# A change to a kernel

A Trainium2 kernel in raw Bass. Each change is traced through the code before it is run; then its result is given, and at the end why.

## The inputs

From the reference program:

~~~python
D_MODEL = 1024
BATCH = 1
SEQ = 1024
DEPTH = 1
D_ATT = D_MODEL // 2
D_SSM = D_MODEL - D_ATT
HEAD_DIM = 64
ATT_HEADS = D_ATT // HEAD_DIM
ATT_KV_HEADS = 2
GQA = ATT_HEADS // ATT_KV_HEADS
KV_DIM = ATT_KV_HEADS * HEAD_DIM
L_CMP = 32
CMP_STRIDE = 16
L_SLC = 64
TOP_N = 8
WIN = 256
QBLK = 128
FORCE_SCORE = 1.0e4
NEG_INF = -1.0e30
SSM_HEAD_DIM = 64
SSM_HEADS = D_SSM // SSM_HEAD_DIM
SSM_GROUPS = 2
HEADS_PER_GROUP = SSM_HEADS // SSM_GROUPS
D_STATE = 128
CONV_W = 4
SSD_CHUNK = 128
D_CONV = D_SSM + 2 * SSM_GROUPS * D_STATE
N_EGROUPS = 4
EXPERTS_PER_GROUP = 4
N_EXPERTS = N_EGROUPS * EXPERTS_PER_GROUP
TOP_K_INNER = 2
D_EXPERT = 256
SPLIT_SIZES = (D_ATT, KV_DIM, KV_DIM, KV_DIM, KV_DIM, KV_DIM, KV_DIM, ATT_HEADS * 3, D_SSM, D_CONV, SSM_HEADS)
D_IN = sum(SPLIT_SIZES)
EPS = 1e-6
kernel_name = "nsa_ssd_hymba_hiermoe_trunk"
~~~

The reference program's inputs, by name, type and shape:

~~~text
x: float32 [1, 1024, 1024]
attn_norm_w: float32 [1, 1024]
w_in: float32 [1, 1024, 2848]
q_norm_w: float32 [1, 64]
k_norm_w: float32 [1, 3, 64]
cmp_pe: float32 [1, 2, 32, 64]
cmp_w1: float32 [1, 2, 2048, 64]
cmp_w2: float32 [1, 2, 64, 64]
attn_out_norm_w: float32 [1, 512]
conv_w: float32 [1, 4, 1024]
conv_b: float32 [1, 1024]
dt_bias: float32 [1, 8]
A_log: float32 [1, 8]
D_skip: float32 [1, 8]
ssm_norm_w: float32 [1, 512]
w_out: float32 [1, 1024, 1024]
ffn_norm_w: float32 [1, 1024]
router_g_w: float32 [1, 1024, 4]
router_g_b: float32 [1, 4]
router_e_w: float32 [1, 1024, 16]
router_e_b: float32 [1, 16]
w_gate: float32 [1, 16, 1024, 256]
w_up: float32 [1, 16, 1024, 256]
w_down: float32 [1, 16, 256, 1024]
~~~

## The kernel

This version passes the check below. Parts that the changes do not touch are left out, as marked.

~~~python
from collections import namedtuple
from contextlib import ExitStack
import concourse.bass as bass
from concourse import mybir
F32 = mybir.dt.float32
BF16 = mybir.dt.bfloat16
I32 = mybir.dt.int32
ACT = mybir.ActivationFunctionType
ALU = mybir.AluOpType
AX = mybir.AxisListType
P = 128
D = 1024
S = 1024
NT = S // P
KD = D // P
HD = 64
NH = 8
NG = 2
GQ = NH // NG
BANK = 512
N_CMP = 63
N_BLK = 16
# ... lines 23 to 26 left out
D_CONV = 1024
N_STATE = 128
SH = 8
# ... lines 30 to 33 left out
N_EXP = 16
# ... lines 35 to 39 left out
NGATE = 24
# ... lines 41 to 44 left out
COL_Q = 0
COL_KV = 512
COL_GATE = COL_KV + 6 * 128
COL_Z = COL_GATE + NGATE
COL_X = COL_Z + D_SSM
COL_DT = COL_X + D_CONV
D_IN = COL_DT + SH
KVB = 256 + NGATE + SH
Z_HEAD = 4
def shape_constants():
# ... lines 55 to 60 left out
    def key_rows(pos, live):
        hot = (pos[None] // HD == np.arange(N_BLK)[:, None]).astype(np.float32)
        sel = hot * live
# ... lines 64 to 90 left out
    rows = np.stack([valid & ~forced, np.where(forced, 1.0e4, np.where(valid, 0.0, -1.0))]).astype(np.float32)
# ... lines 92 to 102 left out
class Names:
    def __init__(self, nc, stack):
        self.nc, self.stack = nc, stack
    def sb(self, name, shape, dt=F32):
        return self.stack.enter_context(self.nc.sbuf_tensor(name, shape, dt))
    def ps(self, name, shape, dt=F32):
        return self.stack.enter_context(self.nc.psum_tensor(name, shape, dt))
    def sem(self, name):
        return self.stack.enter_context(self.nc.semaphore(name))
class Order:
    def __init__(self, engine, sem):
        self.engine, self.sem, self.n = engine, sem, 0
    def mark(self, ins):
        self.n += 1
        ins.then_inc(self.sem, 1)
    def wait(self):
        self.engine.wait_ge(self.sem, self.n)
    def done(self, ins):
        self.mark(ins)
        self.wait()
def build(nc, A, C, out, last="merge"):
# ... lines 124 to 126 left out
        M = {}
# ... lines 128 to 135 left out
    M["ident"] = sb("ident", [P, P])
# ... lines 137 to 141 left out
    M["qkT"] = sb("qkT", [HD, 4])
# ... lines 143 to 146 left out
    M["gate_dt"] = sb("gate_dt", [P, NT, 32])
    M["big_u"] = sb("big_u", [P, KD * S])
    M["big_w"] = sb("big_w", [P, 2 * KD * BANK])
    ring = sb("ring_gate_up", [P, 3 * 4096 + NT * (S + 3)])
# ... lines 151 to 163 left out
    M["misc"] = sb("misc", [P, 3 * 1024])
    M["ones"] = sb("ones", [P, P])[:, :]
    M["ffn_rows"] = sb("ffn_rows", [P, D])[:, :]
    M["ps"] = N.ps("ps", [P, 8, BANK])
# ... lines 168 to 199 left out
        M[name] = view if dt == F32 else view.bitcast(dt)
# ... lines 201 to 227 left out
def transpose_queries(nc, M, u, half):
    c, g = u // NG, u % NG
    dst = M["Q"][0:HD, u % 4, :].rearrange("p (h q) -> p h q", h=GQ)
    src = M["qn"][:, c, g * GQ * HD:(g + 1) * GQ * HD].rearrange("p (h d) -> p h d", h=GQ)
    for i in (2 * half, 2 * half + 1):
        for j in range(HD // 32):
            last = nc.vector.transpose(dst[j * 32:(j + 1) * 32, :, i * 32:(i + 1) * 32],
                                       src[i * 32:(i + 1) * 32, :, j * 32:(j + 1) * 32])
    return last
def project(nc, N, M, A, C, out):
    sem = N.sem
# ... lines 239 to 250 stand in the diff
    ss_q, rs_q = small[:, 16:80], small[:, 80:144]
    ss_k, rs_k = small[:, 144:176], small[:, 176:208]
# ... lines 253 to 259 stand in the diff
    t_full = sem("transposes_full")
    t_free = sem("transposes_evacuated")
    m_full = sem("product_full")
    q_ready = sem("q_normed")
    m_free_act = sem("product_copied")
    vec_full, vec_done = sem("vectors_transposed"), sem("vectors_copied")
    sq_ready, ss_ready, rs_ready = sem("squares_ready"), sem("square_sums_ready"), sem("rstd_ready")
    kn_ready = sem("k_normed")
    conv_in, conv_out, conv_silu = sem("conv_in_ready"), sem("conv_sum_ready"), sem("conv_silu_done")
    ord_act, ord_dve, ord_pool = sem("scalar_order1"), sem("vector_order1"), sem("pool_order1")
    pads = sem("pads_set")
# ... lines 271 to 274 left out
    kvcT = M["kvcT"]
    cols_of = lambda v: slice(v * HD, (v + 1) * HD)
    hid = M["hid"][:, 0:NG * 64].rearrange("p (g n) -> p g n", g=NG)
    w2 = M["cmp_w2"][:, 0:HD]
    k_nat = M["sel_tmp"][0:N_CMP, 0:P].rearrange("p (g d) -> p g d", g=NG)
# ... lines 280 to 297 stand in the diff
        lo, hi = x_weights(p)
# ... lines 299 to 313 stand in the diff
            def load_x(c):
# ... lines 315 to 334 stand in the diff
                    sp.dma_start(v, w_in[:, 4 * i:4 * i + 4, col:col + 2 * P]).then_inc(s_wx[p], 16)
            load_x(0)
            sp.dma_start(ident[:, :], C["ident"]).then_inc(s_const, 16)
# ... lines 338 to 341 left out
            sp.dma_start(r[48:52, :], A["attn_out_norm_w"].rearrange("a (m p) -> (a m) p", p=P)).then_inc(s_rows, 16)
            sp.dma_start(r[52:56, :], A["ssm_norm_w"].rearrange("a (m p) -> (a m) p", p=P)).then_inc(s_rows, 16)
# ... lines 344 to 374 stand in the diff
            vc = M["v_cmp"].rearrange("p (g n) -> p g n", g=NG)
# ... lines 376 to 380 left out
            sp.dma_start(M["before"], C["before"].partition_broadcast(P)).then_inc(s_small, 16)
            sp.wait_ge(q_zeroed, 1)
            for u in range(4):
                sp.dma_start(M["Q"][ROW_SLOPE:ROW_SLOPE + 1, u, :],
                             C["slope_row"][:, (u % NG) * BANK:(u % NG + 1) * BANK]).then_inc(s_slopes, 16)
# ... lines 386 to 391 left out
        def _(pe):
            state = {"t": 0, "m": 0}
            def t_bank(n_ops):
                t = state["t"]
                if t >= 4:
                    pe.wait_ge(t_free, t - 3)
                state["t"] += 1
# ... lines 399 to 408 stand in the diff
                pe.wait_ge(xn_ready, c + 1)
                for j in range(2):
                    b = t_bank(4)
                    for i in range(4):
# ... lines 413 to 444 stand in the diff
                    pe.wait_ge(x_added, 3 * p)
                elif n in (2, 4, 5):
                    pe.wait_ge(x_copied, 4 * p + {2: 1, 4: 2, 5: 3}[n])
                elif n == 3:
# ... lines 449 to 458 stand in the diff
                last.then_inc(x_full, 1)
            pe.wait_ge(s_const, 16)
            pe.wait_ge(s_rows, 8 * 16)
            nc.tensor.transpose(ps[:, 4, 0:64], M["vec_rows"][:, :], ident[0:64, 0:64])
# ... lines 463 to 505 stand in the diff
                    pe.wait_ge(s_cmp, 48)
                    pe.wait_ge(c_read, 1)
                    for l in range(16):
                        for v in range(2):
                            nc.tensor.matmul(ps[cols_of(v), 1, 0:NG * N_CMP].rearrange("e (g n) -> e g n", g=NG),
                                             M["cmp_w1"][:, v, l, :],
                                             kvcT[:, 2 * v:2 * v + 2, 2 * l:2 * l + CSTR * (N_CMP - 1) + 1:CSTR],
# ... lines 513 to 532 left out
        def _(act):
            o = Order(act, ord_act)
            nc.scalar.preload_act_table_set("natural_log_exp_and_others")
            def rstd(ss, rs, n):
                o.done(nc.scalar.activation(rs, ss, ACT.Ln, scale=1.0 / n, bias=M["eps"][:, 0:1]))
                return nc.scalar.activation(rs, rs, ACT.Exp, scale=-0.5)
            def x_stats(c):
# ... lines 540 to 564 stand in the diff
            x_stats(1)
# ... lines 566 to 598 stand in the diff
                    act.wait_ge(c_read, 2)
                    nc.scalar.activation(hid[:, :, 0:N_CMP], ps[:, 1, 0:NG * N_CMP].rearrange("e (g n) -> e g n", g=NG),
                                         ACT.Silu, bias=M["pe_bias"][:, 0:1]).then_inc(c_hid, 1)
                if c == 2:
                    nc.scalar.preload_act_table_set("natural_log_exp_and_others")
                    act.wait_ge(c_read, 3)
                    nc.scalar.activation(k_sq, ps[0:N_CMP, 0, 0:P], ACT.Square).then_inc(c_sq, 1)
# ... lines 606 to 608 left out
        @block.gpsimd
# ... lines 610 to 627 stand in the diff
                nc.gpsimd.tensor_tensor(s2, s1, a11, sub).then_inc(x_sums, 1)
                nc.gpsimd.tensor_tensor(s3, a11, a21, sub).then_inc(x_sums, 1)
# ... lines 630 to 649 stand in the diff
        def _(dve):
            o = Order(dve, ord_dve)
            V_ATT, V_CONVW, V_CONVB = M["V_ATT"], M["V_CONVW"], M["V_CONVB"]
            state = {"t": 0}
# ... lines 654 to 660 stand in the diff
                dve.wait_ge(t_full, state["t"])
                return (state["t"] - 1) % 4
            def evacuate_u(c):
                for j in range(2):
                    b = next_t()
                    nc.vector.tensor_tensor(uT[:, 4 * j:4 * j + 4, c * P:(c + 1) * P],
# ... lines 667 to 681 stand in the diff
            o.done(nc.vector.tensor_scalar(qkT[:, 0:1], qkT[:, 0:1], HD ** -0.5, None, ALU.mult))
            nc.vector.tensor_scalar(qkT[:, 1:4], qkT[:, 1:4], qkT[:, 0:1], None, ALU.mult).then_inc(vec_done, 1)
            dve.wait_ge(vec_done, 1)
            normalise_x(0)
            for c in range(NT):
# ... lines 687 to 736 stand in the diff
                if m >= 2:
# ... lines 738 to 740 left out
                o.done(nc.vector.tensor_scalar(a, conv[:, m, 3:3 + S], w(3), vecT[:, V_CONVB + m:V_CONVB + m + 1],
# ... lines 742 to 744 left out
                nc.vector.scalar_tensor_tensor(a, conv[:, m, 0:S], w(0), a, ALU.mult, ALU.add).then_inc(conv_out, 1)
# ... lines 746 to 763 left out
            nc.vector.tensor_reduce(ss_c, k_sq.rearrange("p (g d) -> p g d", g=NG), AX.X, ALU.add).then_inc(c_ss, 1)
# ... lines 765 to 773 left out
CMP, WIN, SEL = range(3)
# ... lines 775 to 788 left out
def attend(nc, N, M, A, C, out, next_tensor, next_vector):
    sem = N.sem
    ps, ident, identb, Q, qn = M["ps"], M["ident"], M["identb"], M["Q"], M["qn"]
# ... lines 792 to 797 left out
    uT = M["big_u"][:, :].rearrange("p (k t) -> p k t", k=KD)
    w_z = M["big_w"][:, KD * BANK:].rearrange("p (k n) -> p k n", k=KD)
# ... lines 800 to 810 left out
    before = M["before"].rearrange("p (j i) -> p j i", j=N_BLK)
# ... lines 812 to 867 left out
    piece_at, done = {}, 0
# ... lines 869 to 885 left out
    def tensor(pe):
# ... lines 887 to 891 left out
        def scores(j):
# ... lines 893 to 904 left out
            for i, h in enumerate(heads):
# ... lines 906 to 913 left out
                for part in range(0, len(blocks), 4):
                    inner = blocks[part:part + 4]
                    bank = 2 * (j % 2) + (i if len(heads) > 1 else part // 4)
# ... lines 917 to 921 left out
                    far = br == WIN and inner[0] == c - 2
# ... lines 923 to 931 left out
        def transposes(j):
            pe.wait_ge(exp_done, j + 1)
            at = 0
            for k, blocks in enumerate(banks_of(j)):
                bank = transpose_bank(weights_use[banks_before[j] + k])
# ... lines 937 to 985 left out
    def scalar(act):
# ... lines 987 to 1010 left out
        def copy_weights(j):
            if j >= 2:
                act.wait_ge(pv_done, j - 1)
            for k, blocks in enumerate(banks_of(j)):
                act.wait_ge(wT_full, banks_before[j] + k + 1)
                n, w, use = blocks[0][3], len(blocks) * P, banks_before[j] + k
                nc.scalar.activation(weightsT(j)[0:n, k * BANK:k * BANK + w], ps[0:n, 4 + weights_use[use] % 2, 0:w],
                                     ACT.Copy).then_inc(wT_done[k], 1)
# ... lines 1019 to 1130 left out
                    o.done(nc.vector.tensor_tensor(part(0), M["gate_dt"][:, :, NGATE:],
                                                   head_rows[:, 0, :].unsqueeze(1).broadcast_to([P, NT, SH]), ALU.add))
# ... lines 1133 to 1153 left out
    sem = N.sem
    ps, ident, identb, conv, z, tri = M["ps"], M["ident"], M["identb"], M["conv"], M["z"], M["tri"]
# ... lines 1156 to 1165 left out
    junk = M["misc"][:, 2048:2048 + 256]
# ... lines 1167 to 1199 left out
        tok = slice(3 + c * P, 3 + (c + 1) * P)
# ... lines 1201 to 1307 left out
        rows = M["head_rows"]
# ... lines 1309 to 1374 left out
    sem = N.sem
    ps = M["ps"]
# ... lines 1377 to 1385 left out
    ring_gu, ring_d = M["ring_gu"], M["ring_d"]
# ... lines 1387 to 1396 left out
    ident = M["ident"]
# ... lines 1398 to 1403 left out
        last = engine.value_load(M["last_slot"], min_val=PAIRS // P, max_val=SLOTS - 1)
# ... lines 1405 to 1410 left out
        s_w = M["s_expert"]
# ... lines 1412 to 1593 left out
    sem = N.sem
    ps, ident = M["ps"], M["ident"]
# ... lines 1596 to 1614 left out
    before = before_.rearrange("p (j i) -> p j i", j=N_BLK)
# ... lines 1616 to 1633 left out
    (B11, B12), (B21, B22) = M["w_quarter"]
    T1, T2, T4 = M["w_sum"]
    T3 = B12
    PAIRS_T, N_PROD = NT // 2, 7
# ... lines 1638 to 1642 left out
        _, a12, a21, _ = quarters(p)
        rows = [o_att[:, 2 * p + i, :].rearrange("p (k t) -> p k t", k=4) for i in range(2)]
# ... lines 1645 to 1661 left out
    junk, ffn_rows = M["misc"][:, 2048:2048 + D], M["ffn_rows"]
# ... lines 1663 to 1668 left out
    o_full, h_added, rs_ready, hn_ready = sem("out_products"), sem("h_additions"), sem("h_rstd_ready"), sem("hn_ready")
# ... lines 1670 to 1677 left out
    w_in, w_full = sem("weight_operands"), sem("weight_table_full")
# ... lines 1679 to 1766 left out
            def product(p, n, k0=0, k1=4):
                a, b, c = sum_banks(p)
                a11, a12, _, a22 = quarters(p)
                s1, s2, s3, s4 = cat_sums(p)
                bank, left, right, starts = [(a, a11, B11, True), (b, a12, B21, True), (a, s2, T2, False), (c, s1, T1, True),
                                             (a, s3, T3, False), (c, s4, B22, False), (a, a22, T4, False)][n]
                if k0 == 0:
                    read = [None, 6, 1, 7, 3, 4, 5][n]
                    if p == 1 and n in (0, 1, 3):
                        pe.wait_ge(h_added, (3, 2, None, 4)[n])
                    elif n in (1, 3):
                        pe.wait_ge(h_added, so_far(p - 1) + read)
                    elif n >= 2:
                        pe.wait_ge(h_added, so_far(p) + read)
                    if n >= 2:
                        pe.wait_ge(summed, 4 * (p - 1) + [2, 1, 3, 4, 1][n - 2])
                        if p == 1:
                            pe.wait_ge(M["w_out_sums"], [2, 1, 3, 1, 4][n - 2])
                for k in range(k0, k1):
                    last = nc.tensor.matmul(ps[:, bank, :], left[:, k, :], right[:, k, :], start=(k == 0 and starts),
                                            stop=(k == 3), skip_group_check=True)
                if k1 == 4:
                    last.then_inc(o_full, 1)
# ... lines 1790 to 2228 left out
~~~

## The check

Each version is built for the chip and then run in the instruction-level simulator with its race detector on. The run must end, and the outputs must be finite and agree with the reference within bounds. A version can fail by a data race, a semaphore race, a deadlock, NaN or inf, wrong values, a read of memory that it has not written, or a refusal by the build. The simulator fills memory that was never written with NaN and refuses most reads of bytes that still belong to an earlier tile.

## Change 1, to the kernel above

~~~diff
--- before.py
+++ after.py
@@ -239,12 +239,12 @@
     x_in = M["misc"][:, 0:2048].rearrange("p (b n) -> p b n", b=2)
     xn1 = M["misc"][:, 2048:3072]
     uT = M["big_u"][:, :].rearrange("p (k t) -> p k t", k=KD)
-    wbuf = M["big_w"][:, :].rearrange("p (b k n) -> p b k n", b=2, k=KD)
     conv, z, qn = M["conv"], M["z"], M["qn"]
-    square = conv[:, 6, 3:3 + BANK]
-    junk = conv[:, 7, 3:3 + D]
+    z_rows = z[:, :, :].rearrange("p c n -> p (c n)")
     kc_nat = M["o_att"]
-    ks_nat = conv[:, 5, 3:3 + 256]
+    junk = z_rows[:, 0:D]
+    square = [z_rows[:, D:D + BANK], xn1[:, 0:BANK]]
+    ks_nat = [z_rows[:, 1536:1792], xn1[:, 512:768]]
     acc = M["misc"][:, 0:2048].rearrange("p (b n) -> p b n", b=2)
     small = M["small"]
     ss_x, rs_x = small[:, 0:8], small[:, 8:16]
@@ -253,7 +253,7 @@
     ps, ident, vecT, qkT = M["ps"], M["ident"], M["vecT"], M["qkT"]
     s_const, s_rows = sem("const_loaded"), sem("rows_loaded")
     s_x = [sem("x_loaded0"), sem("x_loaded1")]
-    s_w = [sem("w_loaded0"), sem("w_loaded1")]
+    s_wb, s_wq, s_wa, s_wz = sem("w_window_loaded"), sem("w_q_loaded"), sem("w_keys_loaded"), sem("w_z_loaded")
     s_krows = sem("key_rows_loaded")
     x_stat = sem("x_rstd_ready")
     xn_ready = sem("xn_ready")
@@ -280,18 +280,35 @@
     k_sq = M["sel_tmp"][0:N_CMP, P:2 * P]
     ss_c, rs_c = small[0:N_CMP, 208:210], small[0:N_CMP, 210:212]
     w_in = A["w_in"][0].rearrange("(k p) n -> p k n", p=P)
-    Q_, KVA, KVB, Z_ = range(4)
-    T_X, T_KV = 2 * NT, 2 * NT
-    N_PAIR, N_PROD = KD // 2, 7
-    w_of_pair = [[conv[:, 2 + i, 3:3 + D] for i in range(2)]] + \
+    turns = [("x", 0), ("x", 0)]
+    for c in range(NT):
+        turns += ([("x", c + 1)] * 2 if c + 1 < NT else []) + ([("window", c - 1)] if c else [])
+    turns += [("window", NT - 1)]
+    key_tiles = [c for p in range(NT // 2) for c in (p + NT // 2, p)]
+    for c in key_tiles:
+        turns += [("cmp", c), ("sel", c)]
+    def turn(kind, c):
+        return max(i + 1 for i, t in enumerate(turns) if t == (kind, c))
+    LAST_X, LAST_TURN = turn("x", NT - 1), len(turns)
+    N_TOK, N_PROD = NT // 2, 7
+    N_PAIR = N_TOK + KD // 2
+    conv_rows = M["ring_gu"][:, 3 * 4096:]
+    w_window = M["big_w"][:, KD * BANK:KD * BANK + KD * 288].rearrange("p (k n) -> p k n", k=KD)
+    w_q = M["big_w"][:, 0:KD * BANK].rearrange("p (k n) -> p k n", k=KD)
+    w_key = conv_rows[:, 0:KD * BANK].rearrange("p (k n) -> p k n", k=KD)
+    w_z = M["big_w"][:, KD * BANK:].rearrange("p (k n) -> p k n", k=KD)
+    w_of_pair = [[conv[:, 4 + i, 3:3 + D] for i in range(2)]] + \
         [[M["big_w"][:, (2 * b + i) * D:(2 * b + i + 1) * D] for i in range(2)] for b in (0, 1, 0)]
     x_weights = lambda p: [v.rearrange("p (k n) -> p k n", k=4) for v in w_of_pair[p]]
     u_half = [[uT[:, 4 * i:4 * i + 4, j * BANK:(j + 1) * BANK] for j in range(2)] for i in range(2)]
     (B11, B12), (B21, B22) = u_half
     halves = lambda v: [v[:, i * 2048:(i + 1) * 2048].rearrange("p (k n) -> p k n", k=4) for i in range(2)]
     T1, T2 = halves(M["big_w"][:, KD * BANK:])
-    T3, T4 = halves(z[:, :, :].rearrange("p c n -> p (c n)"))
-    sums_even = xn1
+    T4, T3 = halves(z_rows)
+    quarter = lambda v: v.rearrange("p (k n) -> p k n", k=4)
+    Q1, Q2, Q3 = quarter(conv_rows[:, 4108:6156]), quarter(conv_rows[:, 6162:8210]), w_key[:, 0:4, :]
+    Q4 = quarter(M["misc"][:, 0:2048])
+    sums_even = {0: conv[:, 6, 3:3 + D], 2: xn1}
     sums_odd = M["o_att"][:, :, :].rearrange("p c n -> p (c n)")[:, 3064:3064 + D]
     x_banks = lambda p: [(4, 5, 6), (5, 6, 4), (6, 4, 5)][p % 3]
     def w_quarters(p):
@@ -299,15 +316,15 @@
         return lo[:, :, 0:P], hi[:, :, 0:P], lo[:, :, P:2 * P], hi[:, :, P:2 * P]
     def w_sums(p):
         _, a12, a21, _ = w_quarters(p)
-        rows = sums_odd if p % 2 else sums_even
+        rows = sums_odd if p % 2 else sums_even[p]
         s1, s2 = (rows[:, i * BANK:(i + 1) * BANK].rearrange("p (k n) -> p k n", k=4) for i in range(2))
         return s1, s2, a21, a12
     def conv_half(m, half):
         return conv[:, m, 3 + half * BANK:3 + (half + 1) * BANK]
-    s_wx = [sem(f"x_weights_loaded{p}") for p in range(N_PAIR)]
-    u_sums, x_sums = sem("u_sums"), sem("x_weight_sums")
+    s_wx = [sem(f"x_weights_loaded{p}") for p in range(KD // 2)]
+    u_sums, q_sums, x_sums = sem("u_sums"), sem("q_weight_sums"), sem("x_weight_sums")
     x_full, x_copied, x_added = sem("x_products"), sem("x_sums_copied"), sem("x_sums_added")
-    z_bank = lambda c: (7, 5, 6, 4)[c]
+    z_bank = lambda c: (7, 6, 4, 5)[c]
     with nc.Block() as block:
         @block.sync
         def _(sp):
@@ -315,20 +332,8 @@
                 if c >= 2:
                     sp.wait_ge(xn_ready, c - 1)
                 sp.dma_start(x_in[:, c % 2, :], A["x"][0, c * P:(c + 1) * P, :]).then_inc(s_x[c % 2], 16)
-            def load_w(n):
-                b = n % 2
-                if n == KVB:
-                    sp.wait_ge(m_full, NT)
-                    sp.dma_start(wbuf[:, b, :, 0:280],
-                                 w_in[:, :, COL_KV + 512:COL_Z]).then_inc(s_w[b], 16)
-                    sp.dma_start(wbuf[:, b, :, 280:288], w_in[:, :, COL_DT:D_IN]).then_inc(s_w[b], 16)
-                    return
-                if n == Z_:
-                    sp.wait_ge(x_full, N_PROD * (N_PAIR - 1) + 4)
-                col = {Q_: COL_Q, KVA: COL_KV, Z_: COL_Z}[n]
-                for h in range(2):
-                    sp.dma_start(wbuf[:, b, 4 * h:4 * h + 4, :],
-                                 w_in[:, 4 * h:4 * h + 4, col:col + BANK]).then_inc(s_w[b], 16)
+            def load_half(dst, col, h, loaded):
+                sp.dma_start(dst[:, 4 * h:4 * h + 4, :], w_in[:, 4 * h:4 * h + 4, col:col + BANK]).then_inc(loaded, 16)
             def load_x_weights(p):
                 col = COL_X + 2 * p * P
                 for i, v in enumerate(x_weights(p)):
@@ -344,31 +349,40 @@
             sp.dma_start(r[56:64, :], A["ffn_norm_w"].rearrange("a (m p) -> (a m) p", p=P)).then_inc(s_rows, 16)
             sp.dma_start(M["qk_rows"][0:1, :], A["q_norm_w"]).then_inc(s_rows, 16)
             sp.dma_start(M["qk_rows"][1:4, :], A["k_norm_w"][0]).then_inc(s_rows, 16)
+            sp.dma_start(w_window[:, :, 280:288], w_in[:, :, COL_DT:D_IN]).then_inc(s_wb, 16)
+            for h in range(2):
+                sp.dma_start(w_window[:, 4 * h:4 * h + 4, 0:280],
+                             w_in[:, 4 * h:4 * h + 4, COL_KV + 512:COL_Z]).then_inc(s_wb, 16)
             load_x(1)
-            load_w(Q_)
-            load_w(KVA)
             for c in range(2, NT):
                 load_x(c)
+                if 2 <= c < 6:
+                    h = c % 2
+                    if c < 4:
+                        load_half(w_key, COL_KV, h, s_wa)
+                    else:
+                        load_half(w_q, COL_Q, h, s_wq)
             for i, name in enumerate(("dt_bias", "A_log", "D_skip")):
                 sp.dma_start(M["head_rows"][:, i, :], A[name][0].partition_broadcast(P)).then_inc(s_krows, 16)
             sp.dma_start(M["tri"][:, :], C["tri"]).then_inc(s_krows, 16)
             for g in range(NG):
                 sp.dma_start(M["k_sel"][64:KR, g, :], C["key_rows_sel"]).then_inc(s_krows, 16)
                 sp.dma_start(M["k_win"][64:KR, g, :], C["key_rows_win"]).then_inc(s_krows, 16)
+            sp.wait_ge(x_full, N_PROD * (N_TOK - 1) + 4)
             load_x_weights(0)
-            load_w(KVB)
-            sp.wait_ge(t_free, T_X + 2 * NT)
+            load_x_weights(1)
+            load_x_weights(2)
+            sp.wait_ge(t_free, LAST_TURN)
             for v in range(2):
                 sp.dma_start(M["cmp_w1"][:, v], A["cmp_w1"][0, v].rearrange("(l p) e -> p l e", p=P)).then_inc(s_cmp, 16)
             sp.dma_start(M["stage_masks"], C["masks"].rearrange("p a b -> p (a b)")).then_inc(s_stage, 16)
             sp.dma_start(M["stage_cmp"], C["mask_cmp"].rearrange("p a b -> p (a b)")).then_inc(s_stage, 16)
             sp.dma_start(M["kvcT"][64:P, :, 0:S - 1], M["kvcT"][0:HD, :, 1:S]).then_inc(s_cmp, 16)
-            sp.wait_ge(m_full, 3 * NT)
-            load_x_weights(1)
-            load_x_weights(2)
-            sp.wait_ge(x_full, 2 * N_PROD)
+            sp.wait_ge(x_full, N_PROD * (N_TOK + 2))
             load_x_weights(3)
-            load_w(Z_)
+            sp.wait_ge(x_full, N_PROD * (N_PAIR - 1) + 4)
+            for h in range(2):
+                load_half(w_z, COL_Z, h, s_wz)
             sp.wait_ge(x_full, N_PAIR * N_PROD)
             sp.dma_start(M["cmp_w2"][:, 0:HD], A["cmp_w2"][0].rearrange("v d e -> (v d) e")).then_inc(s_small, 16)
             sp.dma_start(M["pe_rows"][0:32, :], A["cmp_pe"][0].rearrange("v (l i) d -> (v l) (i d)", i=2)).then_inc(s_small, 16)
@@ -399,10 +413,8 @@
                 return t % 4
             def m_bank():
                 m = state["m"]
-                if m >= 4 + NT:
-                    pe.wait_ge(kn_ready, m - 3 - NT)
-                elif m >= 4:
-                    pe.wait_ge(q_ready, m - 3)
+                if m >= 4:
+                    pe.wait_ge(kn_ready, m - 3)
                 state["m"] += 1
                 return 4 + m % 4
             def transpose_x(c):
@@ -413,32 +425,25 @@
                         k = 4 * j + i
                         last = nc.tensor.transpose(ps[:, b, i * P:(i + 1) * P], xn1[:, k * P:(k + 1) * P], ident[:, :])
                     last.then_inc(t_full, 1)
-            def chunk_loaded(n):
-                pe.wait_ge(s_w[n % 2], 32 * (n // 2 + 1))
-            def product_natural(n, c, width):
-                if n == Z_:
-                    b = z_bank(c)
-                    if c == 3:
-                        pe.wait_ge(x_copied, 4 * N_PAIR)
-                    elif c >= 1:
-                        pe.wait_ge(x_added, 3 * N_PAIR)
-                else:
-                    b = m_bank()
+            def product_natural(b, w, c, width):
                 for k in range(KD):
-                    last = nc.tensor.matmul(ps[:, b, 0:width], uT[:, k, c * P:(c + 1) * P], wbuf[:, n % 2, k, 0:width],
+                    last = nc.tensor.matmul(ps[:, b, 0:width], uT[:, k, c * P:(c + 1) * P], w[:, k, 0:width],
                                             start=(k == 0), stop=(k == KD - 1))
                 last.then_inc(m_full, 1)
-                return last
-            def product_channels(p, n):
+            def product(p, n):
                 a, b, c = x_banks(p)
-                a11, a12, _, a22 = w_quarters(p)
-                s1, s2, s3, s4 = w_sums(p)
-                bank, left, right, starts = [(a, a11, B11, True), (b, a12, B21, True), (a, s2, T2, False), (c, s1, T1, True),
-                                             (a, s3, T3, False), (c, s4, B22, False), (a, a22, T4, False)][n]
-                if n == 0:
-                    pe.wait_ge(s_wx[p], 32)
+                if p < N_TOK:
+                    tok = lambda v: v[:, :, p * P:(p + 1) * P]
+                    operands = [(tok(B11), w_q[:, 0:4, :]), (tok(B21), w_q[:, 4:8, :]), (tok(T2), Q2), (tok(T1), Q1),
+                                (tok(T3), Q3), (tok(B22), Q4), (tok(T4), w_key[:, 4:8, :])]
+                else:
+                    a11, a12, _, a22 = w_quarters(p - N_TOK)
+                    s1, s2, s3, s4 = w_sums(p - N_TOK)
+                    operands = [(a11, B11), (a12, B21), (s2, T2), (s1, T1), (s3, T3), (s4, B22), (a22, T4)]
+                left, right = operands[n]
+                bank, starts = (a, b, a, c, a, c, a)[n], n in (0, 1, 3)
                 if p == 0 and n in (0, 1, 3):
-                    pe.wait_ge(kn_ready, 2 * NT - 3 + (0, 1, None, 2)[n])
+                    pe.wait_ge(kn_ready, NT - 3 + (0, 1, None, 2)[n])
                 elif n == 0:
                     pe.wait_ge(x_added, 3 * (p - 1) + 1)
                 elif n == 1:
@@ -449,10 +454,17 @@
                     pe.wait_ge(x_copied, 4 * p)
                 else:
                     pe.wait_ge(x_added, 3 * p + 2)
-                if n >= 2:
-                    pe.wait_ge(x_sums, 4 * p + [2, 1, 3, 4, 1][n - 2])
-                    if p == 0:
+                if p == 0:
+                    if n == 0:
+                        pe.wait_ge(s_wq, 32)
+                    if n >= 2:
+                        pe.wait_ge(q_sums, [2, 1, 3, 4, 1][n - 2])
                         pe.wait_ge(u_sums, [3, 2, 1, 1, 4][n - 2])
+                elif p >= N_TOK:
+                    if n == 0:
+                        pe.wait_ge(s_wx[p - N_TOK], 32)
+                    if n >= 2:
+                        pe.wait_ge(x_sums, 4 * (p - N_TOK) + [2, 1, 3, 4, 1][n - 2])
                 for k in range(4):
                     last = nc.tensor.matmul(ps[:, bank, :], left[:, k, :], right[:, k, :], start=(k == 0 and starts),
                                             stop=(k == 3), skip_group_check=True)
@@ -463,43 +475,51 @@
             nc.tensor.transpose(ps[0:HD, 4, 64:68], M["qk_rows"][:, :], ident[0:4, 0:4]).then_inc(vec_full, 1)
             transpose_x(0)
             pe.wait_ge(vec_done, 1)
-            chunk_loaded(Q_)
+            pe.wait_ge(s_wb, 48)
+            def transpose_window(c):
+                pe.wait_ge(kn_ready, c + 1)
+                b = t_bank(2)
+                for g in range(NG):
+                    last = nc.tensor.transpose(ps[0:HD, b, g * P:(g + 1) * P],
+                                               ks_nat[0][:, (c % 2) * P + g * HD:(c % 2) * P + (g + 1) * HD], ident[:, :])
+                last.then_inc(t_full, 1)
+            def transpose_keys(c):
+                i = key_tiles.index(c)
+                pe.wait_ge(kn_ready, NT + i + 1)
+                b = t_bank(4)
+                for j in range(4):
+                    last = nc.tensor.transpose(ps[0:HD, b, j * P:(j + 1) * P], kc_nat[:, c, j * HD:(j + 1) * HD], ident[:, :])
+                last.then_inc(t_full, 1)
+                b = t_bank(2)
+                for g in range(NG):
+                    last = nc.tensor.transpose(ps[0:HD, b, g * P:(g + 1) * P],
+                                               ks_nat[1][:, (i % 2) * P + g * HD:(i % 2) * P + (g + 1) * HD], ident[:, :])
+                last.then_inc(t_full, 1)
             for c in range(NT):
                 if c + 1 < NT:
                     transpose_x(c + 1)
-                pe.wait_ge(t_free, 2 * (c + 1))
-                product_natural(Q_, c, BANK)
-            def transpose_kv(i):
-                c = i % NT
-                pe.wait_ge(kn_ready, i + 1)
-                if i < NT:
-                    b = t_bank(4)
-                    for j in range(4):
-                        last = nc.tensor.transpose(ps[0:HD, b, j * P:(j + 1) * P],
-                                                   kc_nat[:, i, j * HD:(j + 1) * HD], ident[:, :])
-                    last.then_inc(t_full, 1)
-                b = t_bank(2)
-                for g in range(NG):
-                    last = nc.tensor.transpose(ps[0:HD, b, g * P:(g + 1) * P],
-                                               ks_nat[:, (i % 2) * P + g * HD:(i % 2) * P + (g + 1) * HD], ident[:, :])
-                last.then_inc(t_full, 1)
-            for i in range(2 * NT):
-                n = KVA if i < NT else KVB
-                if i % NT == 0:
-                    chunk_loaded(n)
-                product_natural(n, i % NT, BANK if n == KVA else 288)
-                if i >= 1:
-                    transpose_kv(i - 1)
+                pe.wait_ge(t_free, turn("x", c))
+                product_natural(m_bank(), w_window, c, 288)
+                if c >= 1:
+                    transpose_window(c - 1)
             for p in range(N_PAIR):
                 for n in range(N_PROD):
-                    product_channels(p, n)
+                    product(p, n)
                     if p == 0 and n == 0:
-                        transpose_kv(2 * NT - 1)
-            chunk_loaded(Z_)
+                        transpose_window(NT - 1)
+                    if 1 <= p <= N_TOK and n == 1:
+                        transpose_keys(p - 1)
+                    if p < N_TOK and n == 5:
+                        transpose_keys(p + N_TOK)
+            pe.wait_ge(s_wz, 32)
             for c in range(Z_HEAD):
-                product_natural(Z_, c, BANK)
+                if c == 3:
+                    pe.wait_ge(x_copied, 4 * N_PAIR)
+                elif c >= 1:
+                    pe.wait_ge(x_added, 3 * N_PAIR)
+                product_natural(z_bank(c), w_z, c, BANK)
                 if c == 0:
-                    pe.wait_ge(t_free, T_X + 3 * NT)
+                    pe.wait_ge(t_free, LAST_TURN)
                     pe.wait_ge(s_small, 8 * 16)
                     nc.tensor.transpose(ps[:, 0, 0:32], M["pe_rows"][0:32, :], ident[0:32, 0:32]).then_inc(c_full, 1)
                 if c == 1:
@@ -540,25 +560,25 @@
                 act.wait_ge(s_x[c % 2], 16 * (c // 2 + 1))
                 o.done(nc.scalar.activation(junk, x_in[:, c % 2, :], ACT.Square, accum_out=ss_x[:, c:c + 1]))
                 rstd(ss_x[:, c:c + 1], rs_x[:, c:c + 1], D).then_inc(x_stat, 1)
-            def q_stats(c):
+            def window_part(c):
+                b = 4 + c % 4
                 act.wait_ge(m_full, c + 1)
-                nc.scalar.activation(square, ps[:, 4 + c % 4, :], ACT.Square).then_inc(sq_ready, 1)
+                nc.scalar.activation(square[0][:, 0:P], ps[:, b, 0:P], ACT.Square).then_inc(sq_ready, 1)
+                o.mark(nc.scalar.activation(M["v_win"][:, c, :, 0:HD],
+                                            ps[:, b, P:2 * P].rearrange("p (g d) -> p g d", g=NG), ACT.Copy))
+                o.mark(nc.scalar.activation(M["gate_dt"][:, c, :], ps[:, b, 256:288], ACT.Copy))
                 act.wait_ge(ss_ready, c + 1)
+                rstd(ss_k[:, 2 * c:2 * c + 2], rs_k[:, 2 * c:2 * c + 2], HD).then_inc(rs_ready, 1)
+            def q_stats(c, event):
+                nc.scalar.activation(square[1], qn[:, c, :], ACT.Square).then_inc(sq_ready, 1)
+                act.wait_ge(ss_ready, event)
                 rstd(ss_q[:, 8 * c:8 * c + 8], rs_q[:, 8 * c:8 * c + 8], HD).then_inc(rs_ready, 1)
-            def kv_part(i):
-                c, b = i % NT, 4 + i % 4
-                act.wait_ge(m_full, NT + i + 1)
-                if i < NT:
-                    nc.scalar.activation(square[:, 0:P], ps[:, b, 256:384], ACT.Square).then_inc(sq_ready, 1)
-                    o.mark(nc.scalar.activation(kc_nat[:, c, 0:256], ps[:, b, 0:256], ACT.Copy))
-                    o.mark(nc.scalar.activation(M["v_sel"][:, c, :, 0:HD],
-                                                ps[:, b, 384:512].rearrange("p (g d) -> p g d", g=NG), ACT.Copy))
-                else:
-                    nc.scalar.activation(square[:, 0:P], ps[:, b, 0:P], ACT.Square).then_inc(sq_ready, 1)
-                    o.mark(nc.scalar.activation(M["v_win"][:, c, :, 0:HD],
-                                                ps[:, b, P:2 * P].rearrange("p (g d) -> p g d", g=NG), ACT.Copy))
-                    o.mark(nc.scalar.activation(M["gate_dt"][:, c, :], ps[:, b, 256:288], ACT.Copy))
-                act.wait_ge(ss_ready, NT + i + 1)
+            def key_stats(c, event):
+                nc.scalar.activation(square[1][:, 0:P], kc_nat[:, c, 256:384], ACT.Square).then_inc(sq_ready, 1)
+                o.mark(nc.scalar.activation(M["v_sel"][:, c, :, 0:HD],
+                                            kc_nat[:, c, 384:512].rearrange("p (g d) -> p g d", g=NG), ACT.Copy))
+                act.wait_ge(ss_ready, event)
+                i = NT + c
                 rstd(ss_k[:, 2 * i:2 * i + 2], rs_k[:, 2 * i:2 * i + 2], HD).then_inc(rs_ready, 1)
             act.wait_ge(pads, 1)
             x_stats(0)
@@ -566,33 +586,43 @@
             for c in range(NT):
                 if c + 2 < NT:
                     x_stats(c + 2)
-                q_stats(c)
-            for i in range(2 * NT):
-                kv_part(i)
+                window_part(c)
+            def part_copy(p, n, dst, bank):
+                act.wait_ge(x_full, N_PROD * p + n + 1)
+                nc.scalar.activation(dst, ps[:, bank, :], ACT.Copy).then_inc(x_copied, 1)
+            for p in range(N_TOK):
+                a, b, s = x_banks(p)
+                near, far, event = p, p + N_TOK, NT + 4 * p
+                part_copy(p, 0, qn[:, near, :], a)
+                act.wait_ge(x_added, 3 * p + 1)
+                q_stats(near, event + 1)
+                part_copy(p, 2, qn[:, far, :], a)
+                part_copy(p, 3, kc_nat[:, far, :], s)
+                act.wait_ge(x_added, 3 * p + 2)
+                key_stats(far, event + 2)
+                act.wait_ge(x_added, 3 * p + 3)
+                q_stats(far, event + 3)
+                part_copy(p, 6, kc_nat[:, near, :], a)
+                act.wait_ge(x_copied, 4 * p + 4)
+                key_stats(near, event + 4)
             nc.scalar.preload_act_table(ACT.Silu)
             def silu(m):
                 act.wait_ge(conv_out, m + 1)
                 nc.scalar.activation(conv[:, m, 3:3 + S], acc[:, m % 2, :], ACT.Silu).then_inc(conv_silu, 1)
-            def x_copy(p, n, m, half, bank):
-                act.wait_ge(x_full, N_PROD * p + n + 1)
-                nc.scalar.activation(conv_half(m, half), ps[:, bank, :], ACT.Copy).then_inc(x_copied, 1)
-            act.wait_ge(kn_ready, 2 * NT)
-            for p in range(N_PAIR):
+            for p in range(N_TOK, N_PAIR):
                 a, b, s = x_banks(p)
-                lo, hi = 2 * p, 2 * p + 1
-                x_copy(p, 0, lo, 0, a)
-                if p >= 1:
+                lo, hi = 2 * (p - N_TOK), 2 * (p - N_TOK) + 1
+                part_copy(p, 0, conv_half(lo, 0), a)
+                if lo >= 2:
                     silu(lo - 2)
                     silu(hi - 2)
-                x_copy(p, 2, lo, 1, a)
-                if p == 2:
-                    act.wait_ge(t_free, T_X + 2 * NT + NT)
-                x_copy(p, 3, hi, 1, s)
-                x_copy(p, 6, hi, 0, a)
+                part_copy(p, 2, conv_half(lo, 1), a)
+                part_copy(p, 3, conv_half(hi, 1), s)
+                part_copy(p, 6, conv_half(hi, 0), a)
             silu(KD - 2)
             silu(KD - 1)
             for c in range(Z_HEAD):
-                act.wait_ge(m_full, 3 * NT + c + 1)
+                act.wait_ge(m_full, NT + c + 1)
                 nc.scalar.activation(z[:, c, :], ps[:, z_bank(c), :], ACT.Silu if c + 1 < Z_HEAD else ACT.Copy)\
                     .then_inc(m_free_act, 1)
                 if c == 1:
@@ -610,18 +640,18 @@
         def _(pool):
             nc.gpsimd.memset(M["ones"], 1.0)
             nc.gpsimd.memset(M["eps"][:, :], EPS).then_inc(pads, 1)
-            nc.gpsimd.memset(conv[:, :, 0:3], 0.0).then_inc(pads, 1)
             nc.gpsimd.memset(M["v_sel"][:, :, :, HD:HD + 1], 1.0).then_inc(pads, 1)
             nc.gpsimd.memset(M["v_win"][:, :, :, HD:HD + 1], 1.0).then_inc(pads, 1)
-            o = Order(pool, u_sums)
             sub, add = ALU.subtract, ALU.add
             def sums_of_weights(p):
                 a11, _, a21, a22 = w_quarters(p)
                 s1, s2, s3, _ = w_sums(p)
-                if p == 1:
-                    pool.wait_ge(t_free, T_X + 2 * NT)
-                elif p >= 2:
-                    pool.wait_ge(x_full, N_PROD * (p - 2) + 4)
+                if p == 0:
+                    pool.wait_ge(x_full, N_PROD * (N_TOK - 1) + 4)
+                elif p == 1:
+                    pool.wait_ge(t_free, LAST_TURN)
+                else:
+                    pool.wait_ge(x_full, N_PROD * (N_TOK + p - 2) + 4)
                 pool.wait_ge(s_wx[p], 32)
                 nc.gpsimd.tensor_tensor(s1, a21, a22, add).then_inc(x_sums, 1)
                 pool.wait_ge(x_sums, 4 * p + 1)
@@ -630,20 +660,29 @@
             def last_sum(p):
                 _, a12, _, _ = w_quarters(p)
                 _, s2, _, s4 = w_sums(p)
-                pool.wait_ge(x_full, N_PROD * p + 2)
+                pool.wait_ge(x_full, N_PROD * (N_TOK + p) + 2)
                 pool.wait_ge(x_sums, 4 * p + 3)
                 nc.gpsimd.tensor_tensor(s4, a12, s2, sub).then_inc(x_sums, 1)
-            pool.wait_ge(t_free, T_X)
-            o.mark(nc.gpsimd.tensor_tensor(T3, B22, B12, sub))
-            sums_of_weights(0)
-            pool.wait_ge(m_full, 2 * NT)
-            o.done(nc.gpsimd.tensor_tensor(T1, B12, B11, sub))
-            o.done(nc.gpsimd.tensor_tensor(T2, B22, T1, sub))
-            o.mark(nc.gpsimd.tensor_tensor(T4, B21, T2, sub))
-            for p in range(N_PAIR):
+            def by_rows(order, dst, a, b, op):
+                for k in range(4):
+                    last = nc.gpsimd.tensor_tensor(dst[:, k, :], a[:, k, :], b[:, k, :], op)
+                order.done(last)
+            q_order = Order(pool, q_sums)
+            pool.wait_ge(s_wa, 32)
+            by_rows(q_order, Q1, w_key[:, 0:4, :], w_key[:, 4:8, :], add)
+            pool.wait_ge(s_wq, 32)
+            by_rows(q_order, Q2, Q1, w_q[:, 0:4, :], sub)
+            pool.wait_ge(u_sums, 3)
+            by_rows(q_order, Q3, w_q[:, 0:4, :], w_key[:, 0:4, :], sub)
+            by_rows(q_order, Q4, w_q[:, 4:8, :], Q2, sub)
+            for k in range(4):
+                last = nc.gpsimd.tensor_tensor(T4[:, k, :], B21[:, k, :], T2[:, k, :], sub)
+            last.then_inc(u_sums, 1)
+            pool.wait_ge(x_full, N_PROD * N_TOK)
+            nc.gpsimd.memset(conv[:, :, 0:3], 0.0).then_inc(pads, 1)
+            for p in range(KD // 2):
+                sums_of_weights(p)
                 last_sum(p)
-                if p + 1 < N_PAIR:
-                    sums_of_weights(p + 1)
             pool.wait_ge(conv_silu, KD)
             nc.gpsimd.memset(M["misc"][64:P, 0:2048], 0.0).then_inc(q_zeroed, 1)
         @block.vector
@@ -654,7 +693,7 @@
             def normalise_x(c):
                 dve.wait_ge(x_stat, c + 1)
                 if c >= 1:
-                    dve.wait_ge(t_full, 2 * c)
+                    dve.wait_ge(t_full, turn("x", c - 1))
                 nc.vector.tensor_scalar(xn1, x_in[:, c % 2, :], rs_x[:, c:c + 1], None, ALU.mult).then_inc(xn_ready, 1)
             def next_t():
                 state["t"] += 1
@@ -667,15 +706,46 @@
                                             ps[:, b, :].rearrange("p (k t) -> p k t", k=4),
                                             vecT[:, V_ATT + 4 * j:V_ATT + 4 * j + 4].unsqueeze(2).broadcast_to([P, 4, P]),
                                             ALU.mult).then_inc(t_free, 1)
-            def q_norm(c):
-                dve.wait_ge(sq_ready, c + 1)
-                nc.vector.tensor_reduce(ss_q[:, 8 * c:8 * c + 8], square.rearrange("p (h d) -> p h d", h=NH),
+            def q_norm(c, event):
+                dve.wait_ge(sq_ready, event)
+                nc.vector.tensor_reduce(ss_q[:, 8 * c:8 * c + 8], square[1].rearrange("p (h d) -> p h d", h=NH),
                                         AX.X, ALU.add).then_inc(ss_ready, 1)
-                dve.wait_ge(rs_ready, c + 1)
-                nc.vector.tensor_tensor(qn[:, c, :].rearrange("p (h d) -> p h d", h=NH),
-                                        ps[:, 4 + c % 4, :].rearrange("p (h d) -> p h d", h=NH),
-                                        rs_q[:, 8 * c:8 * c + 8].unsqueeze(2).broadcast_to([P, NH, HD]),
+                dve.wait_ge(rs_ready, event)
+                rows = qn[:, c, :].rearrange("p (h d) -> p h d", h=NH)
+                nc.vector.tensor_tensor(rows, rows, rs_q[:, 8 * c:8 * c + 8].unsqueeze(2).broadcast_to([P, NH, HD]),
                                         ALU.mult).then_inc(q_ready, 1)
+            def key_norm(i, j, event, src, before):
+                w = 0 if event <= NT else 1
+                dve.wait_ge(sq_ready, event)
+                nc.vector.tensor_reduce(ss_k[:, 2 * i:2 * i + 2], square[w][:, 0:P].rearrange("p (h d) -> p h d", h=NG),
+                                        AX.X, ALU.add).then_inc(ss_ready, 1)
+                dve.wait_ge(rs_ready, event)
+                if before:
+                    dve.wait_ge(t_full, before)
+                nc.vector.tensor_tensor(ks_nat[w][:, (j % 2) * P:(j % 2) * P + P].rearrange("p (h d) -> p h d", h=NG),
+                                        src.rearrange("p (h d) -> p h d", h=NG),
+                                        rs_k[:, 2 * i:2 * i + 2].unsqueeze(2).broadcast_to([P, NG, HD]),
+                                        ALU.mult).then_inc(kn_ready, 1)
+            def window_norm(c):
+                key_norm(c, c, c + 1, ps[:, 4 + c % 4, 0:P], turn("window", c - 2) if c >= 2 else 0)
+            def select_norm(c, event):
+                j = key_tiles.index(c)
+                key_norm(NT + c, j, event, kc_nat[:, c, 256:384], turn("sel", key_tiles[j - 2]) if j >= 2 else 0)
+            def evacuate_keys(dst, w, c):
+                b = next_t()
+                nc.vector.tensor_scalar(dst[0:HD, :, c * P:(c + 1) * P],
+                                        ps[0:HD, b, 0:2 * P].rearrange("p (g t) -> p g t", g=NG),
+                                        qkT[:, w:w + 1], None, ALU.mult).then_inc(t_free, 1)
+            def evacuate_cmp_sel(c):
+                b = next_t()
+                nc.vector.tensor_copy(M["kvcT"][0:HD, :, c * P:(c + 1) * P],
+                                      ps[0:HD, b, :].rearrange("p (j t) -> p j t", j=4)).then_inc(t_free, 1)
+                evacuate_keys(M["k_sel"], 2, c)
+            u_order = Order(dve, u_sums)
+            def u_sum(dst, a, b):
+                for k in range(4):
+                    last = nc.vector.tensor_tensor(dst[:, k, :], a[:, k, :], b[:, k, :], ALU.subtract)
+                u_order.done(last)
             dve.wait_ge(vec_full, 1)
             o.mark(nc.vector.tensor_copy(vecT[:, :], ps[:, 4, 0:64]))
             o.done(nc.vector.tensor_copy(qkT[:, :], ps[0:HD, 4, 64:68]))
@@ -687,50 +757,45 @@
                 if c + 1 < NT:
                     normalise_x(c + 1)
                 evacuate_u(c)
+                if c >= 2:
+                    evacuate_keys(M["k_win"], 3, c - 2)
                 if c >= 1:
-                    q_norm(c - 1)
-            q_norm(NT - 1)
-            def k_norm(i):
-                b = 4 + i % 4
-                dve.wait_ge(sq_ready, NT + i + 1)
-                nc.vector.tensor_reduce(ss_k[:, 2 * i:2 * i + 2], square[:, 0:P].rearrange("p (h d) -> p h d", h=NG),
-                                        AX.X, ALU.add).then_inc(ss_ready, 1)
-                dve.wait_ge(rs_ready, NT + i + 1)
-                col = 256 if i < NT else 0
-                if i >= 2:
-                    dve.wait_ge(t_full, T_X + (2 * (i - 1) if i - 1 <= NT else 2 * NT + (i - 1 - NT)))
-                nc.vector.tensor_tensor(ks_nat[:, (i % 2) * P:(i % 2) * P + P].rearrange("p (h d) -> p h d", h=NG),
-                                        ps[:, b, col:col + P].rearrange("p (h d) -> p h d", h=NG),
-                                        rs_k[:, 2 * i:2 * i + 2].unsqueeze(2).broadcast_to([P, NG, HD]),
-                                        ALU.mult).then_inc(kn_ready, 1)
-            def evacuate_kv(i):
-                c = i % NT
-                if i < NT:
-                    b = next_t()
-                    nc.vector.tensor_copy(M["kvcT"][0:HD, :, c * P:(c + 1) * P],
-                                          ps[0:HD, b, :].rearrange("p (j t) -> p j t", j=4)).then_inc(t_free, 1)
-                b = next_t()
-                dst, w = (M["k_sel"], 2) if i < NT else (M["k_win"], 3)
-                nc.vector.tensor_scalar(dst[0:HD, :, c * P:(c + 1) * P],
-                                        ps[0:HD, b, 0:2 * P].rearrange("p (g t) -> p g t", g=NG),
-                                        qkT[:, w:w + 1], None, ALU.mult).then_inc(t_free, 1)
-            for i in range(2 * NT):
-                k_norm(i)
-                if i >= 1:
-                    evacuate_kv(i - 1)
-            evacuate_kv(2 * NT - 1)
-            dve.wait_ge(pads, 4)
-            def x_add(p, n, m, half, bank, copies):
+                    window_norm(c - 1)
+            dve.wait_ge(t_free, LAST_X)
+            u_sum(T3, B22, B12)
+            evacuate_keys(M["k_win"], 3, NT - 2)
+            dve.wait_ge(m_full, NT)
+            u_sum(T1, B12, B11)
+            u_sum(T2, B22, T1)
+            window_norm(NT - 1)
+            evacuate_keys(M["k_win"], 3, NT - 1)
+            def part_add(p, n, dst, bank, copies):
                 dve.wait_ge(x_copied, 4 * p + copies)
                 dve.wait_ge(x_full, N_PROD * p + n + 1)
-                v = conv_half(m, half)
-                nc.vector.tensor_tensor(v, ps[:, bank, :], v, ALU.add).then_inc(x_added, 1)
+                nc.vector.tensor_tensor(dst, ps[:, bank, :], dst, ALU.add).then_inc(x_added, 1)
+            for p in range(N_TOK):
+                a, b, s = x_banks(p)
+                near, far, event = p, p + N_TOK, NT + 4 * p
+                part_add(p, 1, qn[:, near, :], b, 1)
+                q_norm(near, event + 1)
+                if p >= 1:
+                    evacuate_cmp_sel(near - 1)
+                part_add(p, 4, kc_nat[:, far, :], a, 3)
+                select_norm(far, event + 2)
+                part_add(p, 5, qn[:, far, :], s, 2)
+                q_norm(far, event + 3)
+                evacuate_cmp_sel(far)
+                select_norm(near, event + 4)
             for m in range(KD):
-                p, (a, b, s) = m // 2, x_banks(m // 2)
+                p = N_TOK + m // 2
+                a, b, s = x_banks(p)
                 if m % 2 == 0:
-                    x_add(p, 1, m, 0, b, 1)
-                    x_add(p, 4, m + 1, 1, a, 3)
-                    x_add(p, 5, m, 1, s, 2)
+                    part_add(p, 1, conv_half(m, 0), b, 1)
+                    if m == 0:
+                        evacuate_cmp_sel(N_TOK - 1)
+                        dve.wait_ge(pads, 4)
+                    part_add(p, 4, conv_half(m + 1, 1), a, 3)
+                    part_add(p, 5, conv_half(m, 1), s, 2)
                     dve.wait_ge(x_added, 3 * p + 3)
                 else:
                     dve.wait_ge(x_copied, 4 * p + 4)
~~~

### Trace

1. The hunks in order.
 - Views: `junk`, `square`, `ks_nat` move from conv rows to `z_rows` and `xn1`.
 - Semaphores: `s_w` becomes `s_wb`, `s_wq`, `s_wa`, `s_wz`; `q_sums` is new.
 - `turns` indexes the transposes. `w_window`, `w_q`, `w_key`, `w_z`, Q1..Q4 are new views; T3 and T4 swap halves of z.
 - SP loads, PE products (pairs 0..3 token products, 4..7 channel products), ACT copies and statistics, Pool sums, and DVE norms and evacuations are reordered.

2. Transpose count. PE issues x0 (2), then per c: x(c+1) (2), then window c-1 for c>=1. `turns` gives x0,x0; c=0: x1,x1; c=1: x2,x2,w0; c=6: x7,x7,w5; c=7: w6; then w7. That is 16+8=24 turns, then cmp,sel for tiles 4,0,5,1,6,2,7,3, 16 more: LAST_TURN=40. PE order after: w7 at p=0,n=0; keys 4 at p=0,n=5; keys 0 at p=1,n=1; keys 5 at p=1,n=5; finally keys 3 at p=4,n=1. Matches.
 DVE order: x0; x1; x2, w0; ... x7, w5; w6; w7; then p=0: keys 4; p=1: keys 0, keys 5; ... channel m=0: keys 3. Matches, so `next_t` stays in step.

3. `turn("x",c)`. turn x0=2, x1=4, x2=6, x3=9, LAST_X=turn x7 = 16+5=21. At c, DVE evacuates x(c) before w(c-2); PE waits `t_free` for turn("x",c). For c=3 turn 9 counts w0 as turn 7, evacuated at DVE c=2 after x2; fine. DVE is in order, so t_free 9 means uT tile 3 is written. `normalise_x(c)` waits t_full turn x(c-1), which protects xn1.

4. Could the window loop deadlock? PE at c=1: transpose_x(2), wait t_free 4, product 1, transpose_window(0) needs kn_ready 1. DVE at c=1: normalise_x(2), evacuate x1, window_norm(0) needing sq_ready 1 from ACT after m_full 1. ACT does x_stats(2) first, which needs the load of x2, waiting xn_ready 1. Closed. t_bank for turn t waits t_free t-3. At c=2: transpose_x(3) are turns index 7,8, waiting t_free 4 and 5; x2 evacuates at DVE c=2 after normalise_x(3), which needs t_full 6, already given. Good. DVE c=2: evacuates w0 (t_full 7, from PE c=1). window_norm(2-1). PE c=2's transpose_window(1) follows. No cycle.

5. SP waits in that phase: load_x(c) waits xn_ready c-1. `load_half(w_key)` at c=2,3 and `w_q` at c=4,5 carry no wait. w_q is the lower half of big_w, w_key is conv_rows[0:4096]. conv rows are 1027 wide: rows 0..3 are columns 0..4108. Q1 is 4108..6156, inside rows 4..5 (4108..6162); Q2 is 6162..8210, rows 6..7 (6162..8216). All fit. Conv zero pads moved after x_full 28, so no early writer touches them.

6. `x_in` reuse: Q4 lies over misc[0:2048], x_in. Pool writes Q4 after u_sums 3, which DVE reaches after every `normalise_x`; ACT's x_stats reads preceded x_stat 8. Closed. DVE `xn1` against square[1] and ks_nat[1]: ACT's first write to square[1] follows x_added 1, after PE product 0; PE read xn1 last in x7's transposes earlier. Closed.

7. z region. `junk` is z_rows[0:1024], square[0] 1024:1536, ks_nat[0] 1536:1792; T4 is z_rows[0:2048], T3 is 2048:4096. T4 is written by Pool after u_sums 3, while DVE's `window_norm(NT - 1)` comes after T2 on DVE. It reads square[0] and writes ks_nat[0], and PE's transpose_window(7) reads it. Does T4 trample these? Pool must first finish Q3 and Q4, but time is not an order. T4 writes z_rows[k*512...]: k=2 covers 1024:1536, k=3 covers 1536:2048. Waits before it: s_wa, s_wq, u_sums 3, own q_sums. u_sums is raised by T3, T1, T2, all before window_norm(7). Also ACT writes square[0] for tile 7 after m_full 8, with no tie to Pool.

8. Is T4 ordered by anything else? `by_rows(q_order, Q4...)` waits for q_sums only; it reads w_q and Q2 and writes misc. T4 reads B21 and T2. Nothing names kn_ready or t_full. The Pool code in the listing and the diff together is complete from `sums_of_weights` to `last_sum`, and the T4 loop directly follows Q4. So nothing orders Pool's T4 rows 2 and 3 after: the DVE reduce of square[0], the DVE write of ks_nat[0][128:256] (z_rows 1664:1792), and the PE transpose read.

9. Does a data dependency order them indirectly? u_sums 3 needs m_full 8 and T2. window_norm(7) follows T2's `u_order.done` on DVE. DVE window_norm(7) needs sq_ready 8 and rs_ready 8 from ACT. Pool needs u_sums 3 and then Q3, Q4. The two chains fork at u_sums 3, and Pool's T4 joins the other only later, at PE p=0,n=6 (u_sums 4). No edge joins them, so with a happens-before detector this is a race of GpSimd writes against DVE and PE accesses, whatever the timing. If the detector compares only actual overlap in time, Pool's Q3 and Q4 (eight 512-element two-input calls, about 1.2 µs each at the Trainium skill's ~2.6 cycles per element on the GPSIMD page) give DVE and PE several microseconds, which would hide it.

10. The same question for T1 and T2 over big_w's upper half, where w_window sits (KD*288=2304 columns, 4096..6400): T1 is written after m_full 8, closing PE's reads. T3 on z_rows 2048:4096 overlaps none of the scratch. `u_sum(T3)` waits t_free 21.

11. PSUM. Products use banks 4..7; p=0 uses a=4,b=5,s=6. Window tiles 4,5,6 sit there; n=0 waits kn_ready 5, n=1 kn_ready 6, n=3 kn_ready 7. But ACT's copies of v_win and gate from those banks: kn_ready c+1 follows rs_ready c+1, which ACT issues after both copies, and rstd's `o.done` waits for the order count covering them. Closed. Tile 7 in bank 7 is not used until z.

12. Strassen signs for tokens: left token halves B11,B21,T2,T1,T3,B22,T4 with Q-sums. Q1=A21+A22 with w_key halves, Q2=Q1-A11, Q3=A11-A21, Q4=A12-Q2: matches s1..s4 (s3 is a11-a21, s4 is a12-s2). Bank use a,b,a,c,a,c,a is as before. The outputs: near q, far q, far key, near key: mirrors lo0, lo1, hi1, hi0. q_sums index [2,1,3,4,1] matches.

13. x weights: pair 0 lands in conv rows 4,5 (Q1) after x_full 25, which covers n=3 of p=3, the last Q1 reader. sums_even[0] is conv row 6, over Q2 (n=2 read). Pair 1 goes to big_w 0:4096, over w_q, read at n=0,1; done. conv_half(lo) and conv_half(hi) in p=4 write rows 0,1 over w_key after x_full 29. Pair 2 (b=1) would be big_w 4096:8192, where T1 and T2 live, if index b=(0,1,0) meant pairs; views are (2b+i)*D, so b=0 is 0:2048 and b=1 2048:4096. Both below T1. Good. sums_odd in o_att 3064 on waits LAST_TURN.

14. Remaining ACT/DVE chain: q_stats event numbering 8+4p+1..4 agrees on sq, ss and rs. square[1] reuse by ACT follows its wait on ss_ready in the prior event. Keys 3 copy of xn1 by sums_even[2] waits x_full 46, after x_full and keys 3. No cycle appears: PE p=1,n=1 keys 0 needs kn_ready 10, which DVE gives at the end of p=0.

15. The ranking: T4 on Pool over square[0] and ks_nat[0] has no ordering edge against window tile 7, certain in the dependency graph though wide apart in time. The rest closes. The forecast is a data race if order is judged by edges; a timing-only detector would let the kernel pass.

Verdict before the run: it fails with a data race (chance of passing: 36 in 100).

### Result

The version failed with a data race.

~~~text
RaceCondition: Single-core race (core 0)
WRITE(ring_gate_up) without proper synchronization with prior op READ(ring_gate_up) which is DVE instruction #62, but this WRITE is only synchronized with DVE instructions through #61.
Prior Instruction I-1352 : DVE TensorReduce wait:S[squares_ready]>=8 out=[dt.float32@small_set+158:[[512, 128], [1, 2]]] in=[dt.float32@ring_gate_up_set+1024:[[20504, 128], [64, 2], [1, 64]]] op=AluOpType.add axis=AxisListType.X  update:S[square_sums_ready]++1
Current Instruction I-1180 :  PL TensorTensor out=[dt.float32@ring_gate_up_set+1024:[[20504, 128], [1, 512]]] in=[dt.float32@big_u_set+6144:[[8192, 128], [1, 512]], dt.float32@big_w_set+7168:[[8192, 128], [1, 512]]] op=AluOpType.subtract 
~~~

## Trying a fix

Step 9 of the trace found it: `squares_ready` 8 marks DVE's reduce of `square[0]` for window tile 7, offset 1024; Pool's write there is row k=2 of `T4`. `turn("window", NT - 1)`, 24, on `t_free` follows the norm and PE's transposes too.

~~~diff
--- before.py
+++ after.py
@@ -676,4 +676,5 @@
             by_rows(q_order, Q3, w_q[:, 0:4, :], w_key[:, 0:4, :], sub)
             by_rows(q_order, Q4, w_q[:, 4:8, :], Q2, sub)
+            pool.wait_ge(t_free, turn("window", NT - 1))
             for k in range(4):
                 last = nc.gpsimd.tensor_tensor(T4[:, k, :], B21[:, k, :], T2[:, k, :], sub)
~~~

Evacuation 24 on DVE follows PE's transposes of tile 7, the norm, the reduce and ACT's square, so all four rows of `T4` come after the scratch uses. No cycle: those transposes follow product 0 of pair 0, while `T4` is first needed by product 6. The remaining risk is a fault that the race hid, such as overlaps in the left-out placement of `cmp_w1` or the staged masks. Chance of passing: 80 in 100.

The patched version passed the check.

The run confirms that nothing else in the patched version fails this check; it was not run on a chip. The patch cures the fault. Rows 0 and 1 of `T4` meet no window scratch yet wait too, so the wait could stand ahead of row 2. `t_full` at the same turn would also do, since PE's transposes are the last use of the scratch, not DVE's evacuation.

## Why change 1 failed

Two engines that touch the same bytes need an edge from the last use of the old contents to the new write. The Trainium skill's big-picture page calls unsynchronised concurrent access to the same memory a real hazard, so the missing edge matters on a chip; whether the accesses would meet in time there was not tested. Before the change the scratch lay in conv rows 5 to 7 and `T4` in z, so no such edge was needed.

The trace in hindsight. The trace's forecast was right. Steps 7 to 9 decided it, finding the exact pair and the fork at `u_sums` 3.

Step 14 is false in "sums_even[2] waits x_full 46": the wait is N_PROD*(N_TOK+2-2)+4 = 32. The step's conclusion stands: PE transposes keys 3 before the products that raise `x_full` to 31 and 32, and `pool.wait_ge(t_free, LAST_TURN)` at pair 1 already puts keys 3 ahead of the write to `xn1`. Step 13 first puts pair 1 at "big_w 0:4096"; it is 0:2048, as that step later says. Step 9's "about 1.2 µs" is 512*2.6/1.2 GHz, about 1.1 µs.

The result settles step 9's doubt whether order is judged by edges: the message speaks of synchronisation, not of time.

To carry over. When scratch views are moved into a buffer that another engine later fills, check that the filler's writes are ordered after the last use of the scratch, read or write, not just after the readiness of its own operands.
